# A change to a kernel

A Trainium2 kernel in raw Bass. Each change is traced through the code before it is run; then its result is given, and at the end why.

## The inputs

From the reference program:

~~~python
D_MODEL = 1024
BATCH = 1
SEQ = 256
DEPTH = 2
GRID_W = 64
CTX_LEN = 256
HEAD_DIM = 64
Q_BLOCK = 128
ROPE_THETA = 10000.0
EPS = 1e-6
MIX_HALF = D_MODEL // 2
NA_HEADS = MIX_HALF // HEAD_DIM
NA_WIN_R = 8
NA_WIN_C = 16
DA_VDIM = 2 * HEAD_DIM
DA_HEADS = MIX_HALF // DA_VDIM
GQA_Q_HEADS = MIX_HALF // HEAD_DIM
GQA_KV_HEADS = GQA_Q_HEADS // 4
HY_WIDTH = MIX_HALF
HY_EMB_DIM = 33
HY_FILTER_ORDER = 64
HY_FAST_DECAY = 0.3
HY_SLOW_DECAY = 1.5
HY_DECAY_TARGET = 1e-2
FFN_HIDDEN = ((8 * D_MODEL // 3 + 255) // 256) * 256
NA_WIDTH = NA_HEADS * HEAD_DIM
DA_QK_WIDTH = DA_HEADS * 2 * HEAD_DIM
DA_V_WIDTH = DA_HEADS * DA_VDIM
EVEN_IN = 3 * NA_WIDTH + 2 * DA_QK_WIDTH + DA_V_WIDTH
EVEN_MIX = NA_WIDTH + DA_V_WIDTH
GQA_Q_WIDTH = GQA_Q_HEADS * HEAD_DIM
GQA_KV_WIDTH = GQA_KV_HEADS * HEAD_DIM
ODD_IN = GQA_Q_WIDTH + 2 * GQA_KV_WIDTH + 3 * HY_WIDTH
ODD_MIX = GQA_Q_WIDTH + HY_WIDTH
N_EVEN = (DEPTH + 1) // 2
N_ODD = DEPTH // 2
F32 = jnp.float32
NSA_HEADS = 8
def setup_inputs(seed=0):
    out = dict(first_inputs(seed))
    for name, value in second_inputs(seed + 1).items():
        if name != "x":
            out[name + "_2"] = value
    return out
def setup_inputs(seed=0):
    import zlib
    import numpy as np
    out = dict(_drawn_inputs(seed))
    spreads = {}
    factors = {'na_q_gain': 6.885,
     'na_k_gain': 7.295,
     'na_rpb': 8.0,
     'da_q_gain': 4.63,
     'da_k_gain': 4.161,
     'da_lambda_k1': 4.857,
     'da_lambda_q2': 5.088,
     'da_lambda_k2': 8.0,
     'gqa_q_gain': 8.0,
     'gqa_k_gain': 8.0,
     'hy_freq': 6.996,
     'rel_bias_2': 4.897,
     'ev_mix_norm_2': 7.458,
     'nsa_q_norm_2': 8.0,
     'nsa_k_norm_2': 8.0,
     'nsa_cmp_pos_2': 8.0,
     'mla_cq_norm_2': 8.0,
     'mla_ckv_norm_2': 8.0,
     'mla_q_norm_2': 8.0,
     'mla_k_norm_2': 8.0,
     'ev_ffn_norm_2': 3.776,
     'od_ffn_norm_2': 23.208,
     'moe_b_router_2': 58.768,
     'od_mix_norm_2': 4.102}
    for name, (base, spread) in spreads.items():
        noise = np.random.default_rng([zlib.crc32(name.encode()), seed]).standard_normal(out[name].shape)
        drawn = base * np.exp(spread * noise) if base else spread * noise
        out[name] = jnp.asarray(drawn.astype(out[name].dtype))
    for name, factor in factors.items():
        out[name] = (out[name] * factor).astype(out[name].dtype)
    return out
~~~

## The kernel

This version passes the check below. Parts that the changes do not touch are left out, as marked.

~~~python
from contextlib import ExitStack
import math
import numpy as np
import concourse.bass as bass
from concourse import mybir
F32 = mybir.dt.float32
F32R = mybir.dt.float32r
ALU = mybir.AluOpType
ACT = mybir.ActivationFunctionType
AX = mybir.AxisListType
P = 128
D = 1024
KT = D // P
TOK = 256
TT = 2 * TOK
GRID_W = 64
HEAD = 64
EPS = 1e-6
FF = 2816
FT = FF // P
FE = 1408
ET = FE // P
NE = 8
N_CMP, CMP_STRIDE, CMP_BLOCK = 15, 16, 32
BUCKETS = 32
MLA_QK, MLA_NOPE, MLA_ROPE = 96, 64, 32
# ... lines 27 to 32 left out
RING = 3
ADA_RING = 5
SLOT = 22 * P
UNITS = 3
SWIGLUS = 3
# ... lines 38 to 49 left out
    ("mla_q", 1), ("mla_k", 1), ("eff_norm", 8), ("od_norm", 8), ("of_norm", 8), ("convw", 24),
    ("router", 64), ("brouter", 8),
]
# ... lines 53 to 59 stand in the diff
    at, out = 0, {}
    for name, n in table:
# ... lines 62 to 65 left out
CCOL, NCON = columns(CONSTS)
class Signal:
    def __init__(self, sem):
        self.sem, self.base = sem, 0
    def at(self, k):
        return self.sem, self.base + k
    def advance(self, n):
        self.base += n
class Chain:
    def __init__(self, sem):
        self.sem, self.base = sem, 0
    def step(self, eng, ins):
        ins.then_inc(self.sem, 1)
        self.base += 1
        eng.wait_ge(self.sem, self.base)
class Machine:
    def __init__(self, nc, stack, dram):
        self.nc, self.dram = nc, dram
        def sb(name, shape):
            return stack.enter_context(nc.sbuf_tensor(name, shape, F32))
        def signal(name):
            return Signal(stack.enter_context(nc.semaphore(name)))
        self.x = sb("x_resid", [P, KT, TT])
        self.h = sb("h_act", [P, KT, TT])
        self.ring = sb("ring", [P, RING, SLOT])
        self.bias = sb("bias", [P, 16 * TOK])
        self.par = sb("par", [P, NPAR])
# ... lines 93 to 98 stand in the diff
        self.sums_ready = signal("sums_ready")
        self.root_ready = signal("root_ready")
# ... lines 101 to 112 left out
        self.up_ready = signal("up_ready")
        self.conv_mid = signal("conv_mid")
# ... lines 115 to 120 stand in the diff
        self.down_added = signal("down_added")
        self.norm_square = signal("norm_square")
# ... lines 123 to 135 left out
        self.swiglu_ready = signal("swiglu_ready")
# ... lines 137 to 148 left out
        self.acts_high = signal("acts_high")
        self.acts_low = signal("acts_low")
        self.weights_high = signal("weights_high")
        self.weights_low = signal("weights_low")
        self.unit_done = signal("unit_done")
# ... lines 154 to 156 left out
        self.landed = [signal(f"chunk_landed{i}") for i in range(RING)]
        self.ada_landed = [signal(f"ada_landed{i}") for i in range(ADA_RING)]
        self.vstep = Chain(stack.enter_context(nc.semaphore("vector_step")))
        self.astep = Chain(stack.enter_context(nc.semaphore("scalar_step")))
# ... lines 161 to 164 left out
        self.chunk = 0
        self.scratch = ExitStack()
    def open_scratch(self):
        def sb(name, width):
            return self.scratch.enter_context(self.nc.sbuf_tensor(f"{name}{self.chunk}", [P, width], F32))
# ... lines 170 to 177 left out
    def c(self, name, i=0, n=None, rows=P):
        a, b = CCOL[name]
        return self.con[0:rows, a + i:(a + i + n) if n else b]
    def slot(self, k):
        return self.ring[:, (self.chunk + k) % RING, :]
    def wait_chunk(self, pe, k, turns=0):
        g = self.chunk + k
        pe.wait_ge(self.landed[g % RING].sem, 16 * (g // RING + 1 + turns))
# ... lines 186 to 188 left out
    def refill(self, sp, frees):
        for k, (signal, value) in enumerate(frees):
            if self.chunk + k + RING < len(self.order):
                sp.wait_ge(*signal.at(value))
                self.load_chunk(sp, self.chunk + k + RING)
def product_stage(m, items, frees):
    nc = m.nc
    with nc.Block(no_gpsimd_drain=True) as block:
# ... lines 197 to 220 left out
    for engine in ("scalar", "vector"):
# ... lines 222 to 230 left out
    with nc.Block(no_gpsimd_drain=True) as block:
# ... lines 232 to 267 left out
def project_stage(m, tiles, frees, ones, inv_width, clear=()):
# ... lines 269 to 273 left out
    side = m.scr[:, 6 * TT:8 * TT].rearrange("p (b t) -> p b t", b=2)
# ... lines 275 to 278 left out
    turned = [i for i in range(n) if tiles[i]["turn"]]
    nth = {i: k for k, i in enumerate(turned)}
    with nc.Block(no_gpsimd_drain=True) as block:
# ... lines 282 to 298 left out
                    tiles[i]["multiply"](pe, m.bank[i % 3]).then_inc(m.product_ready.sem, 1)
# ... lines 300 to 306 left out
                if i >= 3 and tiles[i - 3]["turn"]:
# ... lines 308 to 351 left out
                if 0 <= j < n and tiles[j]["turn"]:
# ... lines 353 to 379 left out
def attention_stage(m, units):
# ... lines 381 to 386 left out
    NB, NT, NS = 6, 3, 3
# ... lines 388 to 390 left out
    top, total, inverse = m.small[:, 0:2 * NB], m.small[:, 2 * NB:3 * NB], m.small[:, 3 * NB:4 * NB]
# ... lines 392 to 394 left out
    with nc.Block(no_gpsimd_drain=True) as block:
# ... lines 396 to 430 left out
        def _(act):
            for i in range(n_steps + 2):
                if i < n_steps:
                    for s in of_step[i]:
# ... lines 435 to 439 left out
                        src = probs[:, s % NB, 0:mp["n"]] if biased else score_bank(s)[:, 0:mp["n"]]
# ... lines 441 to 443 left out
                if i >= 2:
# ... lines 445 to 450 left out
                    act.activation(turned[0:size, j % NT, 0:len(keys) * P], turn_bank(j)[0:size, 0:len(keys) * P],
                                   ACT.Copy).then_inc(m.turned_copied.sem, 1)
        @block.vector
        def _(dve):
            def maximum(s):
# ... lines 456 to 460 left out
                if mp["bias"] is None:
                    dve.reduce_max(t, score_bank(s)[:, 0:mp["n"]], AX.X, negate=True).then_inc(m.max_ready.sem, 1)
# ... lines 463 to 465 left out
                ins = dve.tensor_tensor_reduce(probs[:, s % NB, 0:w], score_bank(s)[:, 0:w], mp["bias"], -1.0, BIG,
                                               ALU.add, ALU.min, first)
# ... lines 468 to 478 left out
                    ins = dve.tensor_scalar(diag[:, s % NB, :], m.c("ident"), inv, None, ALU.mult)
                else:
                    ins = dve.tensor_scalar(diag[:, s % NB, :], m.c("ident"), inv, mp["weight"], ALU.mult, ALU.mult)
                ins.then_inc(m.diag_ready.sem, 1)
            def copy_out(u):
# ... lines 484 to 486 left out
                dve.tensor_copy(units[u]["out"], out_bank(u)[lo_p:hi_p, 0:P]).then_inc(m.values_copied.sem, 1)
            ended = {max(j for j, (v, _) in enumerate(steps) if v == u): u for u in range(len(units))}
# ... lines 489 to 497 stand in the diff
                if i - 4 in ended:
                    copy_out(ended[i - 4])
# ... lines 500 to 515 left out
class Split:
    def __init__(self, m, stack, tag, hidden):
        def sb(name, shape, kind=F32R):
            return stack.enter_context(m.nc.sbuf_tensor(f"{name}_{tag}", shape, kind))
        self.m = m
        self.w_high, self.w_low = sb("w_high", [P, UNITS, FE]), sb("w_low", [P, UNITS, FE])
        self.h_high, self.h_low = sb("h_high", [P, KT, TOK]), sb("h_low", [P, KT, TOK])
        self.y_high, self.y_low = sb("y_high", [P, hidden, TOK]), sb("y_low", [P, hidden, TOK])
        self.silu = sb("silu", [P, SWIGLUS, TOK], F32)
        self.prod = sb("prod", [P, SWIGLUS, TOK], F32)
    def raw(self, u):
        width = self.width
        return self.m.slot(u // 2)[:, u % 2 * width:(u % 2 + 1) * width]
    def high(self, act, u):
        return act.activation(self.w_high[:, u % UNITS, 0:self.width], self.raw(u), ACT.Copy)
    def low(self, dve, u):
        return dve.tensor_tensor(self.w_low[:, u % UNITS, 0:self.width], self.raw(u),
                                 self.w_high[:, u % UNITS, 0:self.width].bitcast(F32), ALU.subtract)
    def multiply(self, pe, out, u, w0, high, low, start, stop):
        b = u % UNITS
        w = slice(w0 * P, (w0 + 1) * P)
        pe.matmul(out, self.w_high[:, b, w], high, start=start, stop=False)
        pe.matmul(out, self.w_high[:, b, w], low, start=False, stop=False)
        return pe.matmul(out, self.w_low[:, b, w], high, start=False, stop=stop)
def unit_width(u, ups):
    return D if u < ups else FE
def ffn_stage(m, name, seq, layer, gate):
    nc = m.nc
    t0, t1 = seq * TOK, (seq + 1) * TOK
    ups, units = 2 * FT, 2 * FT + 2 * KT
    tap = (lambda j, i: m.par[:, bass.ds(j * 3 + (PCOL["fcw"][0] + layer * 3 * FT + i), 1)])
    shift = (lambda j: m.par[:, bass.ds(j + (PCOL["fcb"][0] + layer * FT), 1)])
    hold = ExitStack()
# ... lines 549 to 552 left out
    with nc.Block(no_gpsimd_drain=True) as block:
# ... lines 554 to 587 left out
            def high(u, turns):
                if u % 2 == 0:
                    m.wait_chunk(act, u // 2, turns)
                if u >= UNITS:
                    act.wait_ge(*m.unit_done.at(2 * RING * turns + (u - UNITS + 1)))
                s.width = unit_width(u, ups)
                s.high(act, u).then_inc(m.weights_high.sem, 1)
# ... lines 595 to 631 left out
        def _(dve):
            def low(u, turns):
                dve.wait_ge(*m.weights_high.at(2 * RING * turns + (u + 1)))
                s.width = unit_width(u, ups)
                s.low(dve, u).then_inc(m.weights_low.sem, 1)
# ... lines 637 to 646 left out
            def hidden(j, turns):
                at, b = j + RING * turns, j % SWIGLUS
                y_high = s.y_high[:, bass.ds(at, 1), :].rearrange("p a t -> p (a t)")
                y_low = s.y_low[:, bass.ds(at, 1), :].rearrange("p a t -> p (a t)")
# ... lines 651 to 659 left out
            def body(j, turns):
# ... lines 661 to 666 left out
                if j == 0:
                    for k in range(KT):
                        dve.wait_ge(*m.acts_high.at(k + 1))
                        dve.tensor_tensor(s.h_low[:, k, :], m.h[:, k, t0:t1], s.h_high[:, k, :].bitcast(F32),
                                          ALU.subtract).then_inc(m.acts_low.sem, 1)
            def add(k):
                dve.wait_ge(*m.unit_done.at(ups + 2 * k + 2))
                add_residual(dve, m, m.bank[6 + k % 2], k, t0, gate and gate(k, seq)).then_inc(m.down_added.sem, 1)
# ... lines 675 to 688 left out
    for signal in (m.unit_done, m.weights_high, m.weights_low):
        signal.advance(units)
    for signal in (m.silu_ready, m.swiglu_ready, m.hidden_high, m.hidden_ready):
        signal.advance(FT)
    if layer is not None:
        for signal in (m.conv_mid, m.conv_half, m.conv_ready):
# ... lines 695 to 699 left out
def add_residual(dve, m, bank, k, t0, gate):
    x = m.x[:, k, t0:t0 + TOK]
    if gate is None:
        return dve.tensor_tensor(x, bank[:, 0:TOK], x, ALU.add)
    return dve.scalar_tensor_tensor(out=x, in0=bank[:, 0:TOK], scalar=gate, in1=x, op0=ALU.mult, op1=ALU.add)
def add_residuals(dve, m, bank, k, tokens, gate):
    for f in range(tokens // TOK):
        last = add_residual(dve, m, bank[:, f * TOK:(f + 1) * TOK], k, f * TOK, gate and gate(k, f))
    return last
def out_stage(m, y, tokens, gate):
    def item(k):
        def multiply(pe, bank):
            w = m.slot(k // 2)[:, k % 2 * D:(k % 2 + 1) * D]
            for j in range(KT):
                last = pe.matmul(bank[:, 0:tokens], w[:, j * P:(j + 1) * P], y[:, j, 0:tokens],
                                 start=(j == 0), stop=(j == KT - 1))
            return last
# ... lines 717 to 835 stand in the diff
    select = sc[0:8, 512:512 + NE * P].rearrange("p (e c) -> p e c", e=NE)
    router = m.p("router").rearrange("p (k e) -> p k e", k=KT)
    with nc.Block(no_gpsimd_drain=True) as block:
        @block.tensor
        def _(pe):
            for t in range(2):
                for k in range(KT):
# ... lines 843 to 848 stand in the diff
                                 start=True, stop=True)
            last.then_inc(m.route_pe.sem, 1)
# ... lines 851 to 860 left out
        def _(dve):
# ... lines 862 to 865 left out
            prio = m.c("prio").unsqueeze(1).to_broadcast([P, 2, 8])
            wide = lambda ap: ap.unsqueeze(2).to_broadcast([P, 2, 8])
            for i, src in enumerate((logit, rest)):
# ... lines 869 to 873 left out
                if i == 0:
                    m.vstep.step(dve, dve.scalar_tensor_tensor(out=rest, in0=hit[0], scalar=NEG, in1=logit,
                                                               op0=ALU.mult, op1=ALU.add))
# ... lines 877 to 882 stand in the diff
            m.vstep.step(dve, dve.tensor_tensor(w1, ratio, w0, ALU.mult))
# ... lines 884 to 889 stand in the diff
            for b in range(4):
                m.vstep.step(dve, dve.tensor_copy(m.bias[:, b * 512:(b + 1) * 512], m.bank[2 + b][:, :]))
            m.vstep.step(dve, dve.memset(m.bias[:, NE * TOK:NE * TOK + 512], 0.0))
# ... lines 893 to 895 left out
def setup_stage(m):
# ... lines 897 to 900 left out
    with nc.Block(no_gpsimd_drain=True) as block:
        @block.sync
        def _(sp):
            sp.dma_start(m.par[:, :], m.dram["par"]).then_inc(m.setup_dma.sem, 16)
            sp.dma_start(m.con[:, :], m.dram["con"]).then_inc(m.setup_dma.sem, 16)
            sp.dma_start(early, m.dram["early"]).then_inc(m.setup_dma.sem, 16)
            sp.dma_start(m.x[:, :, :].rearrange("p k t -> p (k t)"), m.dram["x"]).then_inc(m.setup_dma.sem, 16)
# ... lines 908 to 914 left out
        def _(act):
            act.wait_ge(*m.rpb_cleared.at(1))
            act.dma_start(pad[:, 48:79], m.dram["rpb"]).then_inc(m.rpb_loaded.sem, 16)
# ... lines 918 to 932 left out
            act.activation(silu_c, m.p("c").rearrange("p (k s) -> p k s", k=KT), ACT.Silu).then_inc(m.silu_c.sem, 1)
# ... lines 934 to 940 left out
        def _(pe):
# ... lines 942 to 945 left out
            pe.matmul(m.bank[6][:, 0:2], m.c("ones", rows=64), lam, start=True, stop=True).then_inc(m.setup_pe.sem, 1)
# ... lines 947 to 976 left out
    with nc.Block(no_gpsimd_drain=True) as block:
# ... lines 978 to 1021 left out
    def multiply(pe, bank):
        w = m.slot(k // 2)[:, k % 2 * D:(k % 2 + 1) * D]
        for j in range(KT):
            last = pe.matmul(bank[:, 0:tokens], w[:, j * P:(j + 1) * P], m.h[:, j, 0:tokens],
                             start=(j == 0), stop=(j == KT - 1))
        return last
# ... lines 1028 to 1031 left out
    def multiply(pe, bank):
        for k in range(KT):
            last = pe.matmul(bank[:, 0:width], m.h[:, k, t * P:(t + 1) * P], weights(k),
                             start=(k == 0), stop=(k == KT - 1))
        return last
# ... lines 1037 to 1051 left out
    turn = (m.c("rot64"), m.c("cos"), m.c("sin"), TOK)
# ... lines 1053 to 1068 left out
    units = []
# ... lines 1070 to 1091 left out
    with nc.Block(no_gpsimd_drain=True) as block:
# ... lines 1093 to 1114 left out
    for signal in (m.squares_ready, m.sums_ready, m.root_ready, m.tile_normed):
# ... lines 1116 to 1127 left out
    turn = (m.c("rot64"), m.c("cos"), m.c("sin"), TOK)
# ... lines 1129 to 1136 left out
        def conv(dve, bank, i=i):
# ... lines 1138 to 1147 left out
    units = []
# ... lines 1149 to 1160 left out
    sc = m.scr
# ... lines 1162 to 1170 left out
    with nc.Block(no_gpsimd_drain=True) as block:
# ... lines 1172 to 1221 left out
                step(dve.scalar_tensor_tensor(out=bwd[:, t, :], in0=m.bank[2 + 2 * t][:, :], scalar=m.c("row0", t, 1),
                                              in1=decay[:, t, :], op0=ALU.mult, op1=ALU.mult))
# ... lines 1224 to 1238 left out
    tmp = m.scr[:, 2048:3072].rearrange("p (i c) -> p i c", i=2)
    dft = m.slot(1)
    with nc.Block(no_gpsimd_drain=True) as block:
# ... lines 1242 to 1330 left out
        def spread(dve, bank, i=i):
# ... lines 1332 to 1344 left out
        def multiply(pe, bank):
            for j in range(16):
                w = m.slot(2 * s + j // 8)[:, j % 8 * TOK + i * P:j % 8 * TOK + (i + 1) * P]
                last = pe.matmul(bank[:, 0:2 * N_CMP], w, blocks[:, s, j, :, :].rearrange("p g c -> p (g c)"),
                                 start=(j == 0), stop=(j == 15))
            return last
# ... lines 1351 to 1359 left out
        def multiply(pe, bank):
            w = m.p("cw2v").rearrange("p (i c) -> p i c", i=2)
            for i in range(2):
                last = pe.matmul(bank[0:N_CMP, 0:64], hid[:, 1, i, g * N_CMP:(g + 1) * N_CMP], w[:, i, :],
                                 start=(i == 0), stop=(i == 1))
            return last
# ... lines 1366 to 1368 left out
            dve.tensor_scalar(gate_c[:, g, :], gate[:, g, :, 0], m.c("valid", g, 1), None, ALU.mult)
# ... lines 1370 to 1379 left out
        def multiply(pe, bank):
            for s in range(2):
                h = 2 * pair + s
                for i in range(2):
                    last = pe.matmul(bank[0:MLA_QK, s * TOK:(s + 1) * TOK], uq[:, i, h * MLA_QK:(h + 1) * MLA_QK],
                                     cq[:, i, :], start=(i == 0), stop=(i == 1))
            return last
        return multiply
    def key(pair):
        def multiply(pe, bank):
            for s in range(2):
                h = 2 * pair + s
                pe.matmul(bank[0:64, s * TOK:(s + 1) * TOK], uk[:, h * 64:(h + 1) * 64], ckv, start=True, stop=True)
                last = pe.matmul(bank[64:96, s * TOK:(s + 1) * TOK], m.c("ident", 0, 32, rows=32), kr,
                                 start=True, stop=True)
            return last
# ... lines 1396 to 1401 left out
        def multiply(pe, bank):
            return pe.matmul(bank[:, :], ckv[:, t * P:(t + 1) * P], uv, start=True, stop=True)
# ... lines 1404 to 1406 left out
    units = []
# ... lines 1408 to 1440 left out
    parts = [cq[:, 0, :], cq[:, 1, :], ckv]
    with nc.Block(no_gpsimd_drain=True) as block:
# ... lines 1443 to 1475 left out
        def multiply(pe, bank):
            for s, i in enumerate(tiles):
                w = m.slot(i // 2)[:, i % 2 * D:(i % 2 + 1) * D]
                for j in range(KT):
                    last = pe.matmul(bank[:, s * TOK:(s + 1) * TOK], w[:, j * P:(j + 1) * P], m.h[:, j, 0:TOK],
                                     start=(j == 0), stop=(j == KT - 1))
            return last
# ... lines 1483 to 1485 left out
        def convolve(dve, bank, k=k):
# ... lines 1487 to 1498 left out
        def gate(dve, bank, k=k):
# ... lines 1500 to 1509 left out
    with m.nc.Block(no_gpsimd_drain=True) as block:
# ... lines 1511 to 1516 left out
    with m.nc.Block(no_gpsimd_drain=True) as block:
# ... lines 1518 to 1529 left out
        def column(layer, part):
            return lambda k, f: m.mod[:, layer * 48 + part * 8 + k, f:f + 1]
# ... lines 1532 to 1567 left out
def constants():
    f = np.float32
    con = {n: np.zeros((P, b - a), f) for n, (a, b) in CCOL.items()}
# ... lines 1571 to 1590 left out
    con["mcos"][MLA_NOPE:MLA_QK] = np.tile(np.cos(ang).T, (2, 1))
    con["msin"][MLA_NOPE:MLA_QK] = np.tile(np.sin(ang).T, (2, 1))
# ... lines 1593 to 1601 left out
    con["zT"][:33] = np.concatenate([tl[None], np.cos(arg), -np.sin(arg)], 0)
    con["valid"][:] = (i[:, None] + np.array([0, P]) >= CMP_BLOCK - 1)
# ... lines 1604 to 1609 stand in the diff
    dist = TOK - 1 - np.arange(512)
    nf = np.maximum(dist, 16).astype(f)
# ... lines 1612 to 1638 left out
def lay_out(v):
    con, early, decay, dft = constants()
# ... lines 1641 to 1682 left out
    at = np.cumsum([0, 512] + [128] * 6 + [24, 256, 128, 32])
# ... lines 1684 to 1686 left out
    last = widen(np.concatenate([tiles(nckv)[0], moving(np.concatenate([ng, nkr], 1))], 1), 2048)
# ... lines 1688 to 1717 left out
        "down3": np.concatenate([pairs(tiles(w)) for w in v["moe_w_down_2"][0]]),
# ... lines 1719 to 1725 left out
    dram = {name: nc.dram_tensor(f"in_{name}", a.shape, F32, kind="ExternalInput").ap() for name, a in arrays.items()}
# ... lines 1727 to 1730 left out
~~~

## The check

Each version is built for the chip and then run in the instruction-level simulator with its race detector on. The run must end, and the outputs must be finite and agree with the reference within bounds. A version can fail by a data race, a semaphore race, a deadlock, NaN or inf, wrong values, a read of memory that it has not written, or a refusal by the build. The simulator fills memory that was never written with NaN and refuses most reads of bytes that still belong to an earlier tile.

## Change 1, to the kernel above

~~~diff
--- before.py
+++ after.py
@@ -53,7 +53,7 @@
 CONSTS = [
     ("ident", P), ("ones", P), ("ones64", P), ("ones96", P), ("rot64", P), ("rot96", P),
     ("cos", TOK), ("sin", TOK), ("mcos", TOK), ("msin", TOK), ("namask", GRID_W), ("causal", 2 * P),
-    ("zT", TOK), ("valid", 2), ("row0", 2), ("eps", 1), ("zero", TOK), ("prio", 8), ("fold", 2),
+    ("zT", TOK), ("valid", 2), ("row0", 2), ("eps", 1), ("iota", P), ("zero", TOK), ("prio", 8), ("fold", 2),
 ]
 EARLY = [("onehot", 512), ("tabmask", 512)]
 def columns(table):
@@ -93,6 +93,9 @@
         self.con = sb("con", [P, NCON])
         self.mod = sb("mod", [P, 96, 2])
         self.small = sb("small", [P, 96])
+        self.routing = sb("routing", [P, 6 * (NE + 1)])
+        self.most = stack.enter_context(nc.sbuf_tensor("most", [P, 1], mybir.dt.int32))
+        self.zeros = self.bias[:, NE * TOK:NE * TOK + 512]
         self.bank = [stack.enter_context(nc.psum_tensor(f"bank{i}", [P, 512], F32)) for i in range(8)]
         self.product_ready = signal("product_ready")
         self.squares_ready = signal("squares_ready")
@@ -115,6 +118,18 @@
         self.conv_ready = signal("conv_ready")
         self.silu_ready = signal("silu_ready")
         self.share_ready = signal("share_ready")
+        self.mask_ready = signal("mask_ready")
+        self.ranks_ready = signal("ranks_ready")
+        self.tokens_turned = signal("tokens_turned")
+        self.tokens_copied = signal("tokens_copied")
+        self.tokens_moved = signal("tokens_moved")
+        self.place_ready = signal("place_ready")
+        self.gathered = signal("gathered")
+        self.hidden_turned = signal("hidden_turned")
+        self.shared_ready = signal("shared_ready")
+        self.shared_turned = signal("shared_turned")
+        self.back_copied = signal("back_copied")
+        self.out_copied = signal("out_copied")
         self.hidden_high = signal("hidden_high")
         self.hidden_ready = signal("hidden_ready")
         self.down_ready = signal("down_ready")
@@ -489,9 +504,9 @@
             for i in range(n_steps + 4):
                 if i < n_steps:
                     for s in of_step[i]:
-                        maximum(s)
                         if s >= 2:
                             scale(s - 2)
+                        maximum(s)
                 elif i == n_steps:
                     scale(n_maps - 2)
                     scale(n_maps - 1)
@@ -717,119 +732,353 @@
         return [k // 2] if k % 2 == 0 else [], multiply, "vector", \
             lambda dve, bank: add_residuals(dve, m, bank, k, tokens, gate)
     product_stage(m, [item(k) for k in range(KT)], [2 * c + 2 for c in range(KT // 2)])
+CHUNKS = ET + KT // 2
+UPS = 2 * ET
+EXPERT_UNITS = 2 * CHUNKS
+BUFFERS = 3
 def expert_stage(m):
-    nc = m.nc
-    per = ET + KT // 2
-    ups, units = 2 * ET, 2 * per
-    share = m.bias[:, 0:NE * TOK].rearrange("p (e t) -> p e t", e=NE)
-    hold = ExitStack()
-    s = Split(m, hold, "experts", ET)
-    swiglu_bank = lambda j: m.bank[j % SWIGLUS]
-    zeros = m.bias[:, NE * TOK:NE * TOK + 512]
-    total = lambda k: m.bank[4 + k // 2][:, k % 2 * TOK:(k % 2 + 1) * TOK]
-    def earlier(eng, signal, e, j):
-        eng.wait_ge(*signal.at(e * ET + (j - (1 if j < 2 else 2))))
-    with nc.Block(no_gpsimd_drain=True) as block:
+    few, many = ExitStack(), ExitStack()
+    own = Own(m, few)
+    few.close()
+    every = Split(m, many, "experts", ET)
+    many.close()
+    with m.nc.Block(no_gpsimd_drain=True) as block:
         @block.sync
         def _(sp):
-            def refill(e, k):
-                sp.wait_ge(*m.weights_low.at(e * units + (2 * k + 2)))
-                q, ahead = (k + RING) % per, (k + RING) // per
-                src = (m.dram["up3"][bass.ds(e * ET + (ahead * ET + q), 1)] if q < ET
-                       else m.dram["down3"][bass.ds(e * (KT // 2) + (ahead * KT // 2 + q - ET), 1)])
-                w = 2048 if q < ET else SLOT
-                b = (m.chunk + k) % RING
-                sp.dma_start(m.ring[:, b, 0:w], src.rearrange("a p w -> p (a w)")).then_inc(m.landed[b].sem, 16)
-            with sp.Fori(0, NE - 1) as e:
-                for k in range(per):
-                    refill(e, k)
-            for k in range(per - RING):
-                refill(NE - 1, k)
+            most = sp.value_load(m.most[0:1, 0:1], min_val=0, max_val=TOK)
+            with sp.If(most < P + 1):
+                expert_loads(m, sp, 1)
+            with sp.If(most > P):
+                expert_loads(m, sp, 2)
         @block.tensor
         def _(pe):
-            for b in range(4, 8):
-                pe.matmul(m.bank[b][:, :], m.c("ident"), zeros, start=True, stop=False)
-            for k in range(KT):
-                pe.wait_ge(*m.acts_low.at(k + 1))
-            with pe.Fori(0, NE) as e:
-                for j in range(ET):
-                    earlier(pe, m.swiglu_ready, e, j)
-                    for half in range(2):
-                        pe.wait_ge(*m.weights_low.at(e * units + (2 * j + half + 1)))
-                        for k in range(KT):
-                            last = s.multiply(pe, swiglu_bank(j)[:, half * TOK:(half + 1) * TOK], 2 * j + half, k,
-                                              s.h_high[:, k, :], s.h_low[:, k, :], k == 0, k == KT - 1)
-                        last.then_inc(m.unit_done.sem, 1)
-                for k in range(KT):
-                    pe.wait_ge(*m.weights_low.at(e * units + (ups + k + 1)))
-                    for j in range(ET):
-                        if k == 0:
-                            pe.wait_ge(*m.hidden_ready.at(e * ET + (j + 1)))
-                        last = s.multiply(pe, total(k), ups + k, j, s.y_high[:, j, :], s.y_low[:, j, :], False, False)
-                    last.then_inc(m.unit_done.sem, 1)
-            for b in range(4, 8):
-                last = pe.matmul(m.bank[b][:, :], m.c("ident"), zeros, start=False, stop=True)
-            last.then_inc(m.down_ready.sem, 1)
+            most = pe.value_load(m.most[0:1, 0:1], min_val=0, max_val=TOK)
+            with pe.If(most < P + 1):
+                own_tensor(m, own, pe)
+            with pe.If(most > P):
+                dense_tensor(m, every, pe)
         @block.scalar
         def _(act):
-            for k in range(KT):
-                act.activation(s.h_high[:, k, :], m.h[:, k, 0:TOK], ACT.Copy).then_inc(m.acts_high.sem, 1)
-            with act.Fori(0, NE) as e:
-                for u in range(units):
-                    act.wait_ge(*m.unit_done.at(e * units + (u - UNITS + 1)))
-                    if u >= 4 and u % 2 == 0 and u < ups + 4:
-                        j = u // 2 - 2
-                        earlier(act, m.swiglu_ready, e, j)
-                        act.activation(s.silu[:, j % SWIGLUS, :], swiglu_bank(j)[:, 0:TOK], ACT.Silu)\
-                           .then_inc(m.silu_ready.sem, 1)
-                    if u % 2 == 0:
-                        m.wait_chunk(act, u // 2, e * (per // RING))
-                    s.width = unit_width(u, ups)
-                    s.high(act, u).then_inc(m.weights_high.sem, 1)
+            most = act.value_load(m.most[0:1, 0:1], min_val=0, max_val=TOK)
+            with act.If(most < P + 1):
+                own_scalar(m, own, act)
+            with act.If(most > P):
+                dense_scalar(m, every, act)
         @block.vector
         def _(dve):
+            most = dve.value_load(m.most[0:1, 0:1], min_val=0, max_val=TOK)
+            with dve.If(most < P + 1):
+                own_vector(m, own, dve)
+            with dve.If(most > P):
+                dense_vector(m, every, dve)
+def expert_loads(m, sp, parts):
+    def refill(e, k):
+        sp.wait_ge(*m.weights_low.at(e * (CHUNKS * parts) + (k + 1) * parts))
+        q, ahead = (k + RING) % CHUNKS, (k + RING) // CHUNKS
+        src = (m.dram["up3"][bass.ds(e * ET + (ahead * ET + q), 1)] if q < ET
+               else m.dram["down3"][bass.ds(e * (KT // 2) + (ahead * KT // 2 + q - ET), 1)])
+        w = 2048 if q < ET else SLOT
+        b = (m.chunk + k) % RING
+        sp.dma_start(m.ring[:, b, 0:w], src.rearrange("a p w -> p (a w)")).then_inc(m.landed[b].sem, 16)
+    with sp.Fori(0, NE - 1) as e:
+        for k in range(CHUNKS):
+            refill(e, k)
+    for k in range(CHUNKS - RING):
+        refill(NE - 1, k)
+def total(m, k):
+    return m.bank[4 + k // 2][:, k % 2 * TOK:(k % 2 + 1) * TOK]
+def dense_bank(m, j):
+    return m.bank[j % SWIGLUS]
+def earlier(m, eng, signal, e, j):
+    eng.wait_ge(*signal.at(e * ET + (j - (1 if j < 2 else 2))))
+def dense_tensor(m, s, pe):
+    for b in range(4, 8):
+        pe.matmul(m.bank[b][:, :], m.c("ident"), m.zeros, start=True, stop=False)
+    for k in range(KT):
+        pe.wait_ge(*m.acts_low.at(k + 1))
+    with pe.Fori(0, NE) as e:
+        for j in range(ET):
+            earlier(m, pe, m.swiglu_ready, e, j)
+            for half in range(2):
+                pe.wait_ge(*m.weights_low.at(e * EXPERT_UNITS + (2 * j + half + 1)))
+                for k in range(KT):
+                    last = s.multiply(pe, dense_bank(m, j)[:, half * TOK:(half + 1) * TOK], 2 * j + half, k,
+                                      s.h_high[:, k, :], s.h_low[:, k, :], k == 0, k == KT - 1)
+                last.then_inc(m.unit_done.sem, 1)
+        for k in range(KT):
+            pe.wait_ge(*m.weights_low.at(e * EXPERT_UNITS + (UPS + k + 1)))
+            for j in range(ET):
+                if k == 0:
+                    pe.wait_ge(*m.hidden_ready.at(e * ET + (j + 1)))
+                last = s.multiply(pe, total(m, k), UPS + k, j, s.y_high[:, j, :], s.y_low[:, j, :], False, False)
+            last.then_inc(m.unit_done.sem, 1)
+    for b in range(4, 8):
+        last = pe.matmul(m.bank[b][:, :], m.c("ident"), m.zeros, start=False, stop=True)
+    last.then_inc(m.down_ready.sem, 1)
+def dense_scalar(m, s, act):
+    for k in range(KT):
+        act.activation(s.h_high[:, k, :], m.h[:, k, 0:TOK], ACT.Copy).then_inc(m.acts_high.sem, 1)
+    with act.Fori(0, NE) as e:
+        for u in range(EXPERT_UNITS):
+            act.wait_ge(*m.unit_done.at(e * EXPERT_UNITS + (u - UNITS + 1)))
+            if u >= 4 and u % 2 == 0 and u < UPS + 4:
+                j = u // 2 - 2
+                earlier(m, act, m.swiglu_ready, e, j)
+                act.activation(s.silu[:, j % SWIGLUS, :], dense_bank(m, j)[:, 0:TOK], ACT.Silu)\
+                   .then_inc(m.silu_ready.sem, 1)
+            if u % 2 == 0:
+                m.wait_chunk(act, u // 2, e * (CHUNKS // RING))
+            s.width = unit_width(u, UPS)
+            s.high(act, u).then_inc(m.weights_high.sem, 1)
+def dense_vector(m, s, dve):
+    share = m.bias[:, 0:NE * TOK].rearrange("p (e t) -> p e t", e=NE)
+    for k in range(KT):
+        dve.wait_ge(*m.acts_high.at(k + 1))
+        dve.tensor_tensor(s.h_low[:, k, :], m.h[:, k, 0:TOK], s.h_high[:, k, :].bitcast(F32),
+                          ALU.subtract).then_inc(m.acts_low.sem, 1)
+    with dve.Fori(0, NE) as e:
+        for u in range(EXPERT_UNITS):
+            if u >= 4 and u % 2 == 0 and u < UPS + 4:
+                j = u // 2 - 2
+                b = j % SWIGLUS
+                dve.wait_ge(*m.silu_ready.at(e * ET + (j + 1)))
+                dve.tensor_tensor(s.silu[:, b, :], s.silu[:, b, :],
+                                  share[:, bass.ds(e, 1), :].rearrange("p a t -> p (a t)"), ALU.mult)\
+                   .then_inc(m.share_ready.sem, 1)
+                dve.wait_ge(*m.share_ready.at(e * ET + (j + 1)))
+                dve.tensor_tensor(s.prod[:, b, :], s.silu[:, b, :], dense_bank(m, j)[:, TOK:TT], ALU.mult)\
+                   .then_inc(m.swiglu_ready.sem, 1)
+                dve.wait_ge(*m.swiglu_ready.at(e * ET + (j + 1)))
+                dve.tensor_copy(s.y_high[:, j, :], s.prod[:, b, :]).then_inc(m.hidden_high.sem, 1)
+                dve.wait_ge(*m.hidden_high.at(e * ET + (j + 1)))
+                dve.tensor_tensor(s.y_low[:, j, :], s.prod[:, b, :], s.y_high[:, j, :].bitcast(F32),
+                                  ALU.subtract).then_inc(m.hidden_ready.sem, 1)
+            dve.wait_ge(*m.weights_high.at(e * EXPERT_UNITS + (u + 1)))
+            s.width = unit_width(u, UPS)
+            s.low(dve, u).then_inc(m.weights_low.sem, 1)
+    dve.wait_ge(*m.down_ready.at(1))
+    for k in range(KT):
+        add_residual(dve, m, total(m, k), k, 0, None)
+class Own:
+    def __init__(self, m, stack):
+        def sb(name, shape, kind=F32R):
+            return stack.enter_context(m.nc.sbuf_tensor(f"own_{name}", shape, kind))
+        self.m = m
+        self.w_high, self.w_low = sb("w_high", [P, 2 * BUFFERS, FE]), sb("w_low", [P, 2 * BUFFERS, FE])
+        self.x_high, self.x_low = sb("x_high", [P, KT, P]), sb("x_low", [P, KT, P])
+        self.y_high, self.y_low = sb("y_high", [P, ET, P]), sb("y_low", [P, ET, P])
+        self.tokens = sb("tokens", [P, 2, D], F32)
+        self.out = m.h[:, :, TOK:TOK + P]
+        rest = m.bias[:, NE * TOK + 512:]
+        self.place = rest[:, 0:256].rearrange("p (t c) -> p t c", t=2)
+        self.shared = rest[:, 256:512].rearrange("p (t c) -> p t c", t=2)
+        self.back = rest[:, 512:768]
+        self.silu = rest[:, 768:1152].rearrange("p (b t) -> p b t", b=3)
+        self.prod = rest[:, 1152:1536].rearrange("p (b t) -> p b t", b=3)
+    def chunk_out(self, c):
+        return self.m.bank[(0, 1, 3)[c % 3]][:, 0:256]
+    def side(self, n):
+        return self.m.bank[2][:, 0:n]
+    def raw(self, c, width):
+        return self.m.slot(c)[:, 0:2 * width].rearrange("p (a w) -> p a w", a=2)
+    def parts(self, c, width):
+        b = 2 * (c % BUFFERS)
+        return self.w_high[:, b:b + 2, 0:width], self.w_low[:, b:b + 2, 0:width]
+def own_tensor(m, s, pe):
+    def gather(c):
+        for i in range(4):
+            k = 4 * c + i
+            for t in range(2):
+                last = pe.matmul(s.side(512)[:, i * P:(i + 1) * P], s.tokens[:, t, k * P:(k + 1) * P],
+                                 s.place[:, t, :], start=(t == 0), stop=(t == 1))
+        last.then_inc(m.gathered.sem, 1)
+    def product(c, high, low, k):
+        w_high, w_low = (w[:, :, k * P:(k + 1) * P] for w in s.parts(c, FE))
+        out = s.chunk_out(c).rearrange("p (a c) -> p a c", a=2)
+        pe.matmul(out, high, w_high, start=(k == 0), stop=False)
+        pe.matmul(out, low, w_high, start=False, stop=False)
+        return pe.matmul(out, high, w_low, start=False, stop=(k == (KT if c < ET else ET) - 1))
+    def turn(e, j):
+        pe.wait_ge(*m.swiglu_ready.at(e * ET + (j + 1)))
+        if j == 0:
+            pe.wait_ge(*m.back_copied.at(e + 1))
+        else:
+            pe.wait_ge(*m.hidden_ready.at(e * ET + j))
+        pe.transpose(s.side(P), s.prod[:, j % 3, :], m.c("ident")).then_inc(m.hidden_turned.sem, 1)
+    def scatter():
+        for k in range(KT):
+            last = pe.matmul(total(m, k), s.out[:, k, :], s.back, start=False, stop=False)
+        return last
+    for b in range(4):
+        for i in range(4):
+            last = pe.transpose(m.bank[b][:, i * P:(i + 1) * P],
+                                m.h[:, b % 2 * 4 + i, b // 2 * P:(b // 2 + 1) * P], m.c("ident"))
+        last.then_inc(m.tokens_turned.sem, 1)
+    for b in range(4, 8):
+        pe.matmul(m.bank[b][:, :], m.c("ident"), m.zeros, start=True, stop=False)
+    pe.wait_ge(*m.tokens_copied.at(2))
+    pe.wait_ge(*m.tokens_moved.at(2))
+    for c in range(ET, ET + 3):
+        last = pe.matmul(s.chunk_out(c), m.c("ident"), m.zeros[:, 0:256], start=True, stop=True)
+    last.then_inc(m.tokens_turned.sem, 1)
+    pe.wait_ge(*m.place_ready.at(1))
+    gather(0)
+    pe.wait_ge(*m.acts_low.at(1))
+    gather(1)
+    pe.wait_ge(*m.acts_low.at(2))
+    pe.matmul(s.side(256), m.c("ident"), m.zeros[:, 0:256], start=True, stop=True).then_inc(m.shared_turned.sem, 1)
+    with pe.Fori(0, NE) as e:
+        pe.wait_ge(*m.acts_low.at(2 * e + 2))
+        for j in range(ET):
+            pe.wait_ge(*m.weights_low.at(e * CHUNKS + (j + 1)))
+            if j < 3:
+                pe.wait_ge(*m.out_copied.at(4 * e + (2 + j)))
+            else:
+                pe.wait_ge(*m.swiglu_ready.at(e * ET + (j - 2)))
             for k in range(KT):
-                dve.wait_ge(*m.acts_high.at(k + 1))
-                dve.tensor_tensor(s.h_low[:, k, :], m.h[:, k, 0:TOK], s.h_high[:, k, :].bitcast(F32),
-                                  ALU.subtract).then_inc(m.acts_low.sem, 1)
-            with dve.Fori(0, NE) as e:
-                for u in range(units):
-                    if u >= 4 and u % 2 == 0 and u < ups + 4:
-                        j = u // 2 - 2
-                        b = j % SWIGLUS
-                        dve.wait_ge(*m.silu_ready.at(e * ET + (j + 1)))
-                        dve.tensor_tensor(s.silu[:, b, :], s.silu[:, b, :],
-                                          share[:, bass.ds(e, 1), :].rearrange("p a t -> p (a t)"), ALU.mult)\
-                           .then_inc(m.share_ready.sem, 1)
-                        dve.wait_ge(*m.share_ready.at(e * ET + (j + 1)))
-                        dve.tensor_tensor(s.prod[:, b, :], s.silu[:, b, :], swiglu_bank(j)[:, TOK:TT], ALU.mult)\
-                           .then_inc(m.swiglu_ready.sem, 1)
-                        dve.wait_ge(*m.swiglu_ready.at(e * ET + (j + 1)))
-                        dve.tensor_copy(s.y_high[:, j, :], s.prod[:, b, :]).then_inc(m.hidden_high.sem, 1)
-                        dve.wait_ge(*m.hidden_high.at(e * ET + (j + 1)))
-                        dve.tensor_tensor(s.y_low[:, j, :], s.prod[:, b, :], s.y_high[:, j, :].bitcast(F32),
-                                          ALU.subtract).then_inc(m.hidden_ready.sem, 1)
-                    dve.wait_ge(*m.weights_high.at(e * units + (u + 1)))
-                    s.width = unit_width(u, ups)
-                    s.low(dve, u).then_inc(m.weights_low.sem, 1)
-            dve.wait_ge(*m.down_ready.at(1))
-            for k in range(KT):
-                add_residual(dve, m, total(k), k, 0, None)
-    hold.close()
-    for signal in (m.silu_ready, m.share_ready, m.swiglu_ready, m.hidden_high, m.hidden_ready):
-        signal.advance(NE * ET)
-    for signal in (m.unit_done, m.weights_high, m.weights_low):
-        signal.advance(NE * units)
-    m.acts_high.advance(KT)
-    m.acts_low.advance(KT)
-    m.down_ready.advance(1)
-    m.chunk += NE * per
+                last = product(j, s.x_high[:, k, :], s.x_low[:, k, :], k)
+            last.then_inc(m.unit_done.sem, 1)
+            if j >= 2:
+                turn(e, j - 2)
+            if j == 5:
+                pe.wait_ge(*m.out_copied.at(4 * e + 4))
+                pe.wait_ge(*m.back_copied.at(e + 1))
+                scatter()
+        for d in range(4):
+            if d == 1:
+                pe.wait_ge(*m.place_ready.at(e + 2))
+                gather(0)
+            if d == 2:
+                pe.wait_ge(*m.acts_low.at(2 * e + 3))
+                gather(1)
+            if d == 3:
+                pe.wait_ge(*m.shared_ready.at(e + 1))
+                pe.wait_ge(*m.acts_low.at(2 * e + 4))
+                for t in range(2):
+                    last = pe.transpose(s.side(256)[:, t * P:(t + 1) * P], s.shared[:, t, :], m.c("ident"))
+                last.then_inc(m.shared_turned.sem, 1)
+            pe.wait_ge(*m.weights_low.at(e * CHUNKS + (ET + d + 1)))
+            if d < 3:
+                pe.wait_ge(*m.swiglu_ready.at(e * ET + (ET - 2 + d)))
+            else:
+                pe.wait_ge(*m.out_copied.at(4 * e + 5))
+            for j in range(ET):
+                if d == 0:
+                    if j in (2, 6):
+                        turn(e, ET - 2 + j // 6)
+                    pe.wait_ge(*m.hidden_ready.at(e * ET + (j + 1)))
+                last = product(ET + d, s.y_high[:, j, :], s.y_low[:, j, :], j)
+            last.then_inc(m.unit_done.sem, 1)
+    pe.wait_ge(*m.out_copied.at(4 * NE + 4))
+    pe.wait_ge(*m.back_copied.at(NE + 1))
+    scatter()
+    for b in range(4, 8):
+        last = pe.matmul(m.bank[b][:, :], m.c("ident"), m.zeros, start=False, stop=True)
+    last.then_inc(m.down_ready.sem, 1)
+def own_scalar(m, s, act):
+    def tokens_high(n, c):
+        act.wait_ge(*m.gathered.at(n + 1))
+        act.activation(s.x_high[:, 4 * c:4 * c + 4, :], s.side(512).rearrange("p (a t) -> p a t", a=4), ACT.Copy)\
+           .then_inc(m.acts_high.sem, 1)
+    def take_out(d):
+        act.activation(s.out[:, 2 * d:2 * d + 2, :], s.chunk_out(ET + d).rearrange("p (a t) -> p a t", a=2), ACT.Copy)\
+           .then_inc(m.out_copied.sem, 1)
+    def take_back(n):
+        act.wait_ge(*m.shared_turned.at(n + 1))
+        act.activation(s.back, s.side(256), ACT.Copy).then_inc(m.back_copied.sem, 1)
+    for b in range(2, 4):
+        act.wait_ge(*m.tokens_turned.at(b + 1))
+        act.activation(s.tokens[:, b // 2, b % 2 * 512:(b % 2 + 1) * 512], m.bank[b][:, :], ACT.Copy)\
+           .then_inc(m.tokens_copied.sem, 1)
+    act.wait_ge(*m.tokens_turned.at(5))
+    take_out(0)
+    tokens_high(0, 0)
+    with act.Fori(0, NE) as e:
+        for c in range(CHUNKS):
+            act.wait_ge(*m.unit_done.at(e * CHUNKS + (c - BUFFERS + 1)))
+            if c < 3:
+                take_out(c + 1)
+            if c == 0:
+                tokens_high(2 * e + 1, 1)
+            if c == 1:
+                take_back(e)
+            if c >= 3 and c - 3 < ET:
+                j = c - 3
+                act.activation(s.silu[:, j % 3, :], s.chunk_out(j)[:, 0:P], ACT.Silu).then_inc(m.silu_ready.sem, 1)
+            if c == CHUNKS - 1:
+                take_out(0)
+                tokens_high(2 * e + 2, 0)
+            m.wait_chunk(act, c, e * (CHUNKS // RING))
+            width = D if c < ET else FE
+            act.activation(s.parts(c, width)[0], s.raw(c, width), ACT.Copy).then_inc(m.weights_high.sem, 1)
+    for d in range(1, 4):
+        act.wait_ge(*m.unit_done.at(NE * CHUNKS - 3 + d))
+        take_out(d)
+        if d == 1:
+            tokens_high(2 * NE + 1, 1)
+    take_back(NE)
+def own_vector(m, s, dve):
+    column = lambda what, t, e: m.routing[:, bass.ds(e + (2 * what + t) * (NE + 1), 1)]
+    def places(e):
+        for t in range(2):
+            last = dve.tensor_scalar(s.place[:, t, :], m.c("iota"), column(2, t, e), column(0, t, e),
+                                     ALU.is_equal, ALU.mult)
+        last.then_inc(m.place_ready.sem, 1)
+    def tokens_low(n, c):
+        dve.wait_ge(*m.acts_high.at(n + 1))
+        dve.tensor_tensor(s.x_low[:, 4 * c:4 * c + 4, :], s.side(512).rearrange("p (a t) -> p a t", a=4),
+                          s.x_high[:, 4 * c:4 * c + 4, :].bitcast(F32), ALU.subtract).then_inc(m.acts_low.sem, 1)
+    def hidden(e, j):
+        dve.wait_ge(*m.hidden_turned.at(e * ET + (j + 1)))
+        dve.tensor_copy(s.y_high[:, j, :], s.side(P)).then_inc(m.hidden_high.sem, 1)
+        dve.wait_ge(*m.hidden_high.at(e * ET + (j + 1)))
+        dve.tensor_tensor(s.y_low[:, j, :], s.side(P), s.y_high[:, j, :].bitcast(F32), ALU.subtract)\
+           .then_inc(m.hidden_ready.sem, 1)
+    places(0)
+    for b in range(2):
+        dve.wait_ge(*m.tokens_turned.at(b + 1))
+        dve.tensor_copy(s.tokens[:, 0, b * 512:(b + 1) * 512], m.bank[b][:, :]).then_inc(m.tokens_moved.sem, 1)
+    tokens_low(0, 0)
+    with dve.Fori(0, NE) as e:
+        for c in range(CHUNKS):
+            if c == 0:
+                tokens_low(2 * e + 1, 1)
+            if c >= 3 and c - 3 < ET:
+                j = c - 3
+                dve.wait_ge(*m.silu_ready.at(e * ET + (j + 1)))
+                dve.tensor_tensor(s.prod[:, j % 3, :], s.silu[:, j % 3, :], s.chunk_out(j)[:, P:2 * P], ALU.mult)\
+                   .then_inc(m.swiglu_ready.sem, 1)
+            if 5 <= c < CHUNKS - 2:
+                hidden(e, c - 5)
+            if c == CHUNKS - 2:
+                for j in range(c - 5, ET):
+                    hidden(e, j)
+            if c == CHUNKS - 6:
+                places(e + 1)
+            if c == CHUNKS - 5:
+                for t in range(2):
+                    last = dve.tensor_scalar(s.shared[:, t, :], m.c("iota"), column(2, t, e), column(1, t, e),
+                                             ALU.is_equal, ALU.mult)
+                last.then_inc(m.shared_ready.sem, 1)
+            if c == CHUNKS - 1:
+                tokens_low(2 * e + 2, 0)
+            dve.wait_ge(*m.weights_high.at(e * CHUNKS + (c + 1)))
+            width = D if c < ET else FE
+            w_high, w_low = s.parts(c, width)
+            dve.tensor_tensor(w_low, s.raw(c, width), w_high.bitcast(F32), ALU.subtract).then_inc(m.weights_low.sem, 1)
+    tokens_low(2 * NE + 1, 1)
+    dve.wait_ge(*m.down_ready.at(1))
+    for k in range(KT):
+        add_residual(dve, m, total(m, k), k, 0, None)
 def route_stage(m):
     nc = m.nc
     sc = m.scr
     logit = sc[:, 0:16].rearrange("p (t e) -> p t e", t=2)
     hit = [sc[:, 16 + 16 * i:32 + 16 * i].rearrange("p (t e) -> p t e", t=2) for i in range(2)]
-    rest, tmp, weight = (sc[:, 48 + 16 * i:64 + 16 * i].rearrange("p (t e) -> p t e", t=2) for i in range(3))
+    rest, tmp = (sc[:, 48 + 16 * i:64 + 16 * i].rearrange("p (t e) -> p t e", t=2) for i in range(2))
+    chosen, weight, rank = (m.routing[:, :].rearrange("p (w t e) -> p w t e", w=3, t=2)[:, i, :, 0:NE] for i in range(3))
+    before = sc[:, 1600:1600 + P]
+    count = sc[:, 1800:1801]
     top, pick = sc[:, 96:100].rearrange("p (i t) -> p i t", i=2), sc[:, 100:104].rearrange("p (i t) -> p i t", i=2)
     gap, ratio, one, w0, w1 = (sc[:, 104 + 2 * i:106 + 2 * i] for i in range(5))
     turned = sc[0:8, 128:384]
@@ -843,6 +1092,13 @@
                     last = pe.matmul(m.bank[0][:, t * 8:t * 8 + 8], m.h[:, k, t * P:(t + 1) * P], router[:, k, :],
                                      start=(k == 0), stop=(k == KT - 1))
             last.then_inc(m.route_pe.sem, 1)
+            pe.wait_ge(*m.mask_ready.at(1))
+            pe.matmul(m.bank[6][:, 0:8], before, chosen[:, 0, :], start=True, stop=True)
+            pe.matmul(m.bank[6][:, 8:16], m.c("ones"), chosen[:, 0, :], start=True, stop=False)
+            pe.matmul(m.bank[6][:, 8:16], before, chosen[:, 1, :], start=False, stop=True)
+            for t in range(2):
+                last = pe.matmul(m.bank[7][:, 0:8], m.c("ones"), chosen[:, t, :], start=(t == 0), stop=(t == 1))
+            last.then_inc(m.ranks_ready.sem, 1)
             pe.wait_ge(*m.route_dve.at(2))
             for t in range(2):
                 last = pe.matmul(m.bank[1][0:8, t * P:(t + 1) * P], weight[:, t, :], m.c("ident"),
@@ -877,6 +1133,9 @@
             dve.tensor_tensor(gap, top[:, 1, :], top[:, 0, :], ALU.subtract).then_inc(m.route_dve.sem, 1)
             m.vstep.step(dve, dve.tensor_copy(select, m.c("ident", 0, 8, rows=8).unsqueeze(2)
                                               .to_broadcast([8, NE, P])))
+            m.vstep.step(dve, dve.tensor_scalar(before, m.c("causal", P, P), 0.0, None, ALU.is_lt))
+            m.vstep.step(dve, dve.memset(m.routing[:, :], 0.0))
+            dve.tensor_tensor(chosen, hit[0], hit[1], ALU.add).then_inc(m.mask_ready.sem, 1)
             dve.wait_ge(*m.tok_norm.at(1))
             m.vstep.step(dve, dve.tensor_scalar(one, ratio, 1.0, None, ALU.add))
             m.vstep.step(dve, dve.reciprocal(w0, one))
@@ -884,6 +1143,10 @@
             m.vstep.step(dve, dve.tensor_tensor(tmp, hit[0], wide(w0), ALU.mult))
             m.vstep.step(dve, dve.tensor_tensor(hit[1], hit[1], wide(w1), ALU.mult))
             dve.tensor_tensor(weight, tmp, hit[1], ALU.add).then_inc(m.route_dve.sem, 1)
+            dve.wait_ge(*m.ranks_ready.at(1))
+            m.vstep.step(dve, dve.tensor_copy(rank, m.bank[6][:, 0:16].rearrange("p (t e) -> p t e", t=2)))
+            m.vstep.step(dve, dve.reduce_max(count, m.bank[7][:, 0:8], AX.X))
+            m.vstep.step(dve, dve.tensor_copy(m.most[:, :], count))
             dve.wait_ge(*m.route_pe.at(2))
             dve.tensor_copy(turned, m.bank[1][0:8, 0:TOK]).then_inc(m.route_dve.sem, 1)
             dve.wait_ge(*m.route_pe.at(3))
@@ -1604,6 +1867,7 @@
     con["row0"][:] = 1
     con["row0"][0, 0] = 0
     con["eps"][:] = EPS
+    con["iota"][:] = i
     con["prio"][:] = np.arange(8, 0, -1)
     con["fold"][:] = (i[:, None] % 32 == np.arange(2)[None, :])
     early = np.zeros((P, 1024), f)
~~~

### Trace

1. Hunks in order.
- `CONSTS` gains `iota` (128 columns).
- `Machine` gains `routing` [P,54], `most` int32 [P,1], the `zeros` view (bias columns 2048..2559) and twelve semaphores.
- Attention: `scale(s - 2)` moves ahead of `maximum(s)`.
- `expert_stage` branches on `most`. `Own` packs each expert's tokens, using banks 0, 1, 3 for chunks, 2 as side bank and 4-7 as totals. The dense path moves into functions. The closing `advance` calls and `m.chunk +=` go.
- Routing adds `before`, `chosen`, `rank`, `count` and banks 6 and 7.
- `constants()` fills `iota`.

2. Attention. Could `scale(s - 2)` now wait for something only `maximum(s)` releases? It consumes map s-2, whose maximum was issued two maps earlier. The printed ACT loop takes maps in order, so its exponential for s-2 does not follow `maximum(s)`. Slots s%6 and (s-2)%6 differ. The bodies with the waits are partly left out; the printed lines show no cycle.

3. Routing operands. `before` is `causal[:, P:2P] < 0`. For a causal mask over query rows, that is 1 at [p,c] when c > p, so `before.T @ chosen` counts earlier chosen tokens. The fill of `causal` is left out. Bank 6: columns 0:8 are a closed group; columns 8:16 start with `ones` times tile 0 and add `before` times tile 1. The second start clears bits, not data, so 0:8 survives. Bank 7 holds counts on every partition.

4. Order in routing. `before` and the memset of `routing` are stepped. `chosen` increments `mask_ready`, which PE awaits. The in-place scaling of `hit[1]` follows several stepped instructions. `weight` is written after the memset. DVE reads banks 6 and 7 after `ranks_ready`; `count` is stepped before the int32 copy and `most` is stepped before the block ends. Scratch columns 1600..1727 and 1800 miss `select` (512..1535). `column(what,t,e)` = e+(2·what+t)·9 matches the "(w t e)" view; column 8 is zero from the memset, for `places(8)`.

5. Space. Own: weights 2·6·1408·4 = 67584, x 8192, y 11264, tokens 8192, total 95232 B. The FFN Split with hidden 22 takes 33792+16384+45056+6144 = 101376 B, so Own is smaller than a stage that already fits beside the persistent tensors. `rest` has 4096-2560 = 1536 columns and its last view ends at 1536. Both handles are used after their stacks close, and overlap; only one branch runs and nothing printed allocates afterwards. Both Ifs are complementary: `< 129` and `> 128`.

6. Own prologue. PE transposes into banks 0..3; DVE copies 0,1 and ACT copies 2,3. PE awaits `tokens_moved` 2 and `tokens_copied` 2 before zeroing chunk banks 11,12,13 (3,0,1) and gathering into bank 2. `gathered`=1, ACT gives `acts_high`=1, DVE gives `acts_low`=1, PE gathers half 1. ACT's c=0 calls `tokens_high(1,1)`, then DVE `acts_low`=2, and PE zeroes bank 2 for `take_back(0)`. `s.out` is h columns 256..383, while the transposes read 0..255.

7. Chunk banks. `out_copied` is 1 before the loop, and each expert adds three at c=0..2 and one at c=14. PE j=0,1,2 awaits 4e+2,3,4, exactly the copies of banks 0,1,3. For j≥3, `swiglu_ready` 11e+j-2 is product j-3, the same bank. d=0,1,2 await products 8,9,10 (banks 3,0,1); d=3 awaits 4e+5, the copy of chunk 11 from bank 3. All correct.

8. Weight buffers. ACT at chunk c awaits `unit_done` 15e+c-2, so chunk c-3 is finished, and DVE's low read preceded it through `weights_low`. The refill awaits 15e+k+1, when both raw readers are done. The turns are 5 per expert, and 15 is a multiple of 3.

9. Deadlock on turns? At PE j=5, `turn(e,3)` awaits `swiglu_ready` 11e+4 and `hidden_ready` 11e+3. `hidden(2)` is at DVE c=7, after product 4, which needs ACT c=7 with `unit_done` 15e+5; PE has finished chunks 0..5. In d=0, j=2 turns 9 and needs hidden 8 at DVE c=13, after product 10; ACT c=13 needs `unit_done` 15e+11, which is met. `turn(10)` at j=6 follows hidden 9. No cycle.

10. Tail of an expert. `gather(0)` at d=1 follows `hidden_ready` 11e+11, so bank 2 is free. `gather(1)` needs `acts_low` 2e+3 from c=14, where ACT awaits `unit_done` 15e+12, met after d=0. At d=3, `acts_low` 2e+4 comes from the next c=0, where ACT awaits 15e+13, met after d=1. For e=7 the code after both loops supplies it. `shared` was written at c=10.

11. Reuse of slots. `prod[j%3]` is overwritten at c=j+3, after `hidden(j-3)` at c=j+2 awaited its transpose. `silu[j%3]` is guarded by `unit_done` for chunk j, which awaited product j-3. `y_high` for the next expert follows its own `turn(0)`, behind all down matmuls in PE order. `take_back` and `take_out` overwrite after units that follow the j=5 `scatter`.

12. Final counts: `out_copied` 1+32+3 = 36 = 4·8+4; `back_copied` 9; `unit_done` 120. Accumulation in banks 4-7 starts with the zero matmul and no other start touches those banks.

13. Arithmetic: tokens.T @ place gives [channel,position]; x.T @ w gives [position,hidden]; the transpose gives [hidden,position]; the down product gives [position,channel]; out.T @ back gives [channel,token]. Weighting moves from hidden to `back`, which is linear. Empty positions are zero. Operands of f32r matmuls are written as f32r by ACT or DVE, and PSUM writes are fp32.

14. Removed advances matter only if a later stage uses those signals. up3/down3 serve the second layer's MoE, apparently the last; the caller is left out.

15. No fault was found. The riskiest access is the shared side bank 2, closed by `acts_low.at(2 * e + 4)` before the shared transposes. The remaining risk is handles used after close and unseen lines. The forecast is a pass.

Verdict before the run: it passes the check (chance of passing: 77 in 100).

### Result

The version passed the check.

## Why change 1 passed

A near version failed with a data race:

~~~text
PsumBankConflict: PSUM bank conflict (core 0): Activation READ(bank0) and the earlier PE WRITE(bank0) both use PSUM bank 0, partitions 0-31, and nothing orders them: the earlier instruction is PE instruction #8734 and engine Activation is only synchronized with PE instructions through #8730.
Prior Instruction I-14550 :  PE Matmult out=[dt.float32@bank0_set+384:[[512, 128], [1, 128]]] in=[dt.float32@bias_set+2688:[[4096, 128], [1, 128]], dt.float32@own_tokens_set+1408:[[2048, 128], [1, 128]]] start_tensor_calc=False stop_tensor_calc=True tile_size=(128, 128) tile_position=(0, 0)  update:S[gathered]++1
[cut]
~~~

From that version to this one (the hunks that bear on the fault; 4 others are left out):

~~~diff
--- before.py
+++ after.py
@@ -876,12 +876,8 @@
         self.silu = rest[:, 768:1152].rearrange("p (b t) -> p b t", b=3)
         self.prod = rest[:, 1152:1536].rearrange("p (b t) -> p b t", b=3)
-    def up_out(self, j):
-        return self.m.bank[j % 3 // 2][:, j % 3 % 2 * 256:j % 3 % 2 * 256 + 256]
-    def gather_out(self, c):
-        return self.m.bank[0][:, c % 2 * 256:c % 2 * 256 + 256]
-    def turn_out(self, j):
-        return self.m.bank[1][:, 256 + j % 2 * P:256 + (j % 2 + 1) * P]
-    def down_out(self, d):
-        return self.m.bank[2 + d // 2][:, d % 2 * 256:(d % 2 + 1) * 256]
+    def chunk_out(self, c):
+        return self.m.bank[(0, 1, 3)[c % 3]][:, 0:256]
+    def side(self, n):
+        return self.m.bank[2][:, 0:n]
     def raw(self, c, width):
         return self.m.slot(c)[:, 0:2 * width].rearrange("p (a w) -> p a w", a=2)
@@ -891,21 +887,23 @@
 def own_tensor(m, s, pe):
     def gather(c):
-        for i in range(2):
+        for i in range(4):
+            k = 4 * c + i
             for t in range(2):
-                k = 2 * c + i
-                last = pe.matmul(s.gather_out(c)[:, i * P:(i + 1) * P], s.tokens[:, t, k * P:(k + 1) * P],
+                last = pe.matmul(s.side(512)[:, i * P:(i + 1) * P], s.tokens[:, t, k * P:(k + 1) * P],
                                  s.place[:, t, :], start=(t == 0), stop=(t == 1))
         last.then_inc(m.gathered.sem, 1)
-    def product(out, high, low, c, k):
+    def product(c, high, low, k):
         w_high, w_low = (w[:, :, k * P:(k + 1) * P] for w in s.parts(c, FE))
-        n = KT if c < ET else ET
-        out = out.rearrange("p (a c) -> p a c", a=2)
+        out = s.chunk_out(c).rearrange("p (a c) -> p a c", a=2)
         pe.matmul(out, high, w_high, start=(k == 0), stop=False)
         pe.matmul(out, low, w_high, start=False, stop=False)
-        return pe.matmul(out, high, w_low, start=False, stop=(k == n - 1))
+        return pe.matmul(out, high, w_low, start=False, stop=(k == (KT if c < ET else ET) - 1))
     def turn(e, j):
         pe.wait_ge(*m.swiglu_ready.at(e * ET + (j + 1)))
-        pe.wait_ge(*m.hidden_ready.at(e * ET + (j - 1)))
-        pe.transpose(s.turn_out(j), s.prod[:, j % 3, :], m.c("ident")).then_inc(m.hidden_turned.sem, 1)
+        if j == 0:
+            pe.wait_ge(*m.back_copied.at(e + 1))
+        else:
+            pe.wait_ge(*m.hidden_ready.at(e * ET + j))
+        pe.transpose(s.side(P), s.prod[:, j % 3, :], m.c("ident")).then_inc(m.hidden_turned.sem, 1)
     def scatter():
         for k in range(KT):
@@ -921,19 +919,23 @@
     pe.wait_ge(*m.tokens_copied.at(2))
     pe.wait_ge(*m.tokens_moved.at(2))
-    for b in range(2, 4):
-        last = pe.matmul(m.bank[b][:, :], m.c("ident"), m.zeros, start=True, stop=True)
+    for c in range(ET, ET + 3):
+        last = pe.matmul(s.chunk_out(c), m.c("ident"), m.zeros[:, 0:256], start=True, stop=True)
     last.then_inc(m.tokens_turned.sem, 1)
     pe.wait_ge(*m.place_ready.at(1))
-    for c in range(4):
-        if c >= 2:
-            pe.wait_ge(*m.acts_low.at(c - 1))
-        gather(c)
+    gather(0)
+    pe.wait_ge(*m.acts_low.at(1))
+    gather(1)
+    pe.wait_ge(*m.acts_low.at(2))
+    pe.matmul(s.side(256), m.c("ident"), m.zeros[:, 0:256], start=True, stop=True).then_inc(m.shared_turned.sem, 1)
     with pe.Fori(0, NE) as e:
-        pe.wait_ge(*m.acts_low.at(4 * e + 4))
+        pe.wait_ge(*m.acts_low.at(2 * e + 2))
         for j in range(ET):
             pe.wait_ge(*m.weights_low.at(e * CHUNKS + (j + 1)))
-            pe.wait_ge(*m.swiglu_ready.at(e * ET + (j - 2 if j >= 3 else 0)))
+            if j < 3:
+                pe.wait_ge(*m.out_copied.at(4 * e + (2 + j)))
+            else:
+                pe.wait_ge(*m.swiglu_ready.at(e * ET + (j - 2)))
             for k in range(KT):
-                last = product(s.up_out(j), s.x_high[:, k, :], s.x_low[:, k, :], j, k)
+                last = product(j, s.x_high[:, k, :], s.x_low[:, k, :], k)
             last.then_inc(m.unit_done.sem, 1)
             if j >= 2:
@@ -943,22 +945,28 @@
                 pe.wait_ge(*m.back_copied.at(e + 1))
                 scatter()
-        turn(e, ET - 2)
-        pe.wait_ge(*m.place_ready.at(e + 2))
-        gather(0)
-        turn(e, ET - 1)
         for d in range(4):
             if d == 1:
+                pe.wait_ge(*m.place_ready.at(e + 2))
+                gather(0)
+            if d == 2:
+                pe.wait_ge(*m.acts_low.at(2 * e + 3))
+                gather(1)
+            if d == 3:
                 pe.wait_ge(*m.shared_ready.at(e + 1))
+                pe.wait_ge(*m.acts_low.at(2 * e + 4))
                 for t in range(2):
-                    last = pe.transpose(s.turn_out(t), s.shared[:, t, :], m.c("ident"))
+                    last = pe.transpose(s.side(256)[:, t * P:(t + 1) * P], s.shared[:, t, :], m.c("ident"))
                 last.then_inc(m.shared_turned.sem, 1)
-            if d >= 1:
-                pe.wait_ge(*m.acts_low.at(4 * e + (4 + d - 1)))
-                gather(d)
             pe.wait_ge(*m.weights_low.at(e * CHUNKS + (ET + d + 1)))
+            if d < 3:
+                pe.wait_ge(*m.swiglu_ready.at(e * ET + (ET - 2 + d)))
+            else:
+                pe.wait_ge(*m.out_copied.at(4 * e + 5))
             for j in range(ET):
                 if d == 0:
+                    if j in (2, 6):
+                        turn(e, ET - 2 + j // 6)
                     pe.wait_ge(*m.hidden_ready.at(e * ET + (j + 1)))
-                last = product(s.down_out(d), s.y_high[:, j, :], s.y_low[:, j, :], ET + d, j)
+                last = product(ET + d, s.y_high[:, j, :], s.y_low[:, j, :], j)
             last.then_inc(m.unit_done.sem, 1)
     pe.wait_ge(*m.out_copied.at(4 * NE + 4))
@@ -971,9 +979,12 @@
     def tokens_high(n, c):
         act.wait_ge(*m.gathered.at(n + 1))
-        act.activation(s.x_high[:, 2 * c:2 * c + 2, :], s.gather_out(c).rearrange("p (a t) -> p a t", a=2), ACT.Copy)\
+        act.activation(s.x_high[:, 4 * c:4 * c + 4, :], s.side(512).rearrange("p (a t) -> p a t", a=4), ACT.Copy)\
            .then_inc(m.acts_high.sem, 1)
     def take_out(d):
-        act.activation(s.out[:, 2 * d:2 * d + 2, :], s.down_out(d).rearrange("p (a t) -> p a t", a=2), ACT.Copy)\
+        act.activation(s.out[:, 2 * d:2 * d + 2, :], s.chunk_out(ET + d).rearrange("p (a t) -> p a t", a=2), ACT.Copy)\
            .then_inc(m.out_copied.sem, 1)
+    def take_back(n):
+        act.wait_ge(*m.shared_turned.at(n + 1))
+        act.activation(s.back, s.side(256), ACT.Copy).then_inc(m.back_copied.sem, 1)
     for b in range(2, 4):
         act.wait_ge(*m.tokens_turned.at(b + 1))
~~~

Bank 2 is the place most easily broken. It carries the gathers, the hidden transposes and the shared transposes, while ACT and DVE both read it. PE writes `gather(0)`, executes `pe.wait_ge(*m.acts_low.at(1))`, and only then issues `gather(1)`. `tokens_low` waits for `acts_high`, so one `acts_low` increment proves that both readers of the half have finished. In the loop `acts_low.at(2 * e + 3)` and `acts_low.at(2 * e + 4)` do the same, and the hidden transposes are guarded by `hidden_ready`, or by `back_copied` for the first of each expert.

The near version kept two gather halves in bank 0 and waited only from `c >= 2`. The message's write is at bank 0 column 384, with token offset 1408 = 1024 + 384. That is t=1, k=3, the last matmul of old `gather(1)`. Activation is ordered only through #8730, four matmuls before #8734, which fits the end of `gather(0)`. The read is likely old `tokens_high(0, 0)` on columns 0 to 255 of the same bank. The old loop had the same gap: its `gather(1)` waited for `4e+4`, while the low copy of its `gather(0)` is number `4e+5`.

The deciding rule, in the message and the Trainium skill's PSUM page, is that two engines may not be in one bank and quadrant at once, disjoint columns included.

On a chip. No chip run of this version is shown, and a pass in the simulator leaves that open.

The trace in hindsight. Step 6 decided it: the prologue runs `gathered`=1, `acts_high`=1, `acts_low`=1, and only then the second gather, which is the order the near version lacked. Step 10 does the same for the loop with `2e+3` and `2e+4`. The totals in step 12 recount to 36, 9 and 120, and the 95232 and 101376 bytes of step 5 hold.

Steps 2, 3 and 14 rested on left-out lines: the attention waits, the fill of `causal`, and the caller after the removed advances. Step 5 took the FFN's hidden size of 22 from a left-out call. The pass settles these for the simulator on the paths this run took, as well as the handles used after their stack closes in the branch that ran.

To carry over. When several intermediates are packed into one PSUM bank, check that each new PE write waits for every ACT and DVE reader of that bank, even where the columns are disjoint, in the prologue as well as in the loop.
